# A change to a kernel

A Trainium2 kernel in raw Bass. Each change is traced through the code before it is run; then its result is given, and at the end why.

## The inputs

From the reference program:

~~~python
D_MODEL = 1024
BATCH = 1
SEQ = 512
DEPTH = 2
GRID_W = 64
CTX_LEN = 256
HEAD_DIM = 64
ATTN_HEADS = 8
KV_HEADS = 2
Q_PER_KV = ATTN_HEADS // KV_HEADS
ATTN_WIDTH = ATTN_HEADS * HEAD_DIM
KV_WIDTH = KV_HEADS * HEAD_DIM
WINDOW = 128
BLOCK = 128
FOURIER_GROUPS = 4
FOURIER_GROUP_DIM = 64
FOURIER_WIDTH = FOURIER_GROUPS * FOURIER_GROUP_DIM
CONV_GROUPS = 4
CONV_WIDTH = 256
CONV_TAPS = 3
MIX_WIDTH = ATTN_WIDTH + FOURIER_WIDTH + CONV_WIDTH
PROJ_SIZES = (ATTN_WIDTH, KV_WIDTH, KV_WIDTH, ATTN_WIDTH,
              FOURIER_WIDTH, FOURIER_WIDTH,
              CONV_WIDTH, CONV_WIDTH, CONV_WIDTH, CONV_WIDTH)
PROJ_WIDTH = 2 * ATTN_WIDTH + 2 * KV_WIDTH + 2 * FOURIER_WIDTH + 4 * CONV_WIDTH
ROPE_FREQS = HEAD_DIM // 4
ROPE_BASE = 10000.0
NORM_EPS = 1e-6
A_HEADS = 6
A_PAIRS = ((128, 1), (512, 4), (2048, 16))
B_HEADS = 4
B_QK_DIM = 32
B_V_DIM = 2 * B_QK_DIM
C_HEADS = 6
C_Q_LORA = 256
C_KV_LORA = 128
C_NOPE = 64
C_ROPE = 32
C_V = 64
ROPE_THETA = 10000.0
def setup_inputs(seed=0):
    out = dict(first_inputs(seed))
    for name, value in second_inputs(seed + 1).items():
        if name != "x":
            out[name + "_2"] = value
    return out
def setup_inputs(seed=0):
    import zlib
    import numpy as np
    out = dict(_drawn_inputs(seed))
    spreads = {}
    factors = {'b_mod': 2.918,
     'sink': 8.0,
     'conv_b': 8.0,
     'q_norm_g_2': 8.0,
     'kv_norm_g_2': 8.0,
     'diff_lambda_2': 7.142,
     'subln_g_2': 6.466}
    for name, (base, spread) in spreads.items():
        noise = np.random.default_rng([zlib.crc32(name.encode()), seed]).standard_normal(out[name].shape)
        drawn = base * np.exp(spread * noise) if base else spread * noise
        out[name] = __import__('jax').numpy.asarray(drawn.astype(out[name].dtype))
    for name, factor in factors.items():
        out[name] = (out[name] * factor).astype(out[name].dtype)
    return out
~~~

## The kernel

This version passes the check below. Parts that the changes do not touch are left out, as marked.

~~~python
from contextlib import ExitStack
import numpy as np
import concourse.bass as bass
from concourse import mybir
F32 = mybir.dt.float32
F32R = mybir.dt.float32r
ALU = mybir.AluOpType
ACT = mybir.ActivationFunctionType
AX_X = mybir.AxisListType.X
P = 128
D = 1024
KD = D // P
SEQ, CTX, DEPTH = 512, 256, 2
XT, CT = SEQ // P, CTX // P
TOK = SEQ + CTX
NT = XT + CT
HD = 64
# ... lines 18 to 21 left out
A_HEADS, B_HEADS, C_HEADS = 6, 4, 6
# ... lines 23 to 27 left out
UP_SLOT = 1
TILE = 2048
PIECE = 512
HALF = 1024
ROPE = 32
QC = HD + ROPE
class Signal:
    def __init__(self, nc, ctx, seen, name):
        self.sem = ctx.enter_context(nc.semaphore(name))
        self.seen = seen.setdefault(name, {})
        self.count = 0
    def nth(self, key, by=1):
        self.count += by
        self.seen[key] = self.count
        return by
    def name_latest(self, key):
        self.seen[key] = self.count
    def at(self, key):
        return self.seen.get(key, 1)
    def after(self, key):
        return self.sem, self.at(key)
def _constants():
# ... lines 50 to 65 left out
    c["rot"] = rotation(P, 16)
# ... lines 67 to 93 left out
    pick = np.zeros((2, A_HEADS + B_HEADS), f)
# ... lines 95 to 103 left out
def _program(nc, I, out, seen):
    ctx = ExitStack()
    with ctx:
        base = -(-nc.sbuf_base // 64) * 64
        names = {}
        def at(name, shape, off, dt=F32):
            n = 4 * int(np.prod(shape[1:]))
            assert base + off + n <= nc.sbuf_usable_end, (name, off, n)
            names[name] = (off, n)
            return nc.alloc_sbuf_tensor_at(name, shape, dt, offset=base + off)
        off = 0
        def put(name, shape, dt=F32):
# ... lines 116 to 124 left out
        rot = put("rot", [P, P])
# ... lines 126 to 139 left out
        table = put("table", [BUCKETS + 2, A_HEADS + B_HEADS])
# ... lines 141 to 199 left out
        qr = at("qr", [P, 2, SEQ], names["g_hi"][0] + 4 * C_HEADS * SEQ)
# ... lines 201 to 212 left out
        bq = put("bq", [P, 2 * B_HEADS, SEQ], F32R)
        bk = put("bk", [P, 2 * B_HEADS, SEQ], F32R)
        vb = put("vb", [P, XT, 256])
        strips = put("strips", [P, B_HEADS + A_HEADS - 1, SEQ])
        c_in = at("c_in", [P, XT, 416], names["strips"][0] + 4 * B_HEADS * SEQ)
# ... lines 218 to 223 left out
        vc = at("vc", [P, XT, 384], names["w_lo"][0] + 4 * TILE * UP_SLOT)
        sc2 = [at(f"sc2_{i}", [P, SEQ], names["w_hi"][0] + 4 * (TILE * UP_SLOT + SEQ * i)) for i in range(4)]
        sc2.append(at("sc2_4", [P, SEQ], names["w_lo"][0] + 4 * (TILE * UP_SLOT + XT * 384)))
# ... lines 227 to 238 left out
        rr = at("rr", [A_HEADS + B_HEADS, SEQ + P], uf_at)
        hot = at("hot", [BUCKETS + 2, SEQ + P], uf_at + 4 * (SEQ + P))
        junk = at("junk", [P, D], uf_at)
        ps = ctx.enter_context(nc.psum_tensor("ps", [P, 8, 512], F32))
        ps_flat = ps[:].rearrange("p b n -> p (b n)")
        row = nc.dram_tensor("bias_row", [A_HEADS + B_HEADS, SEQ + P], F32).ap()
        scratch = nc.dram_tensor("bias_rows", [A_HEADS + B_HEADS, P * (SEQ + P)], F32).ap()
# ... lines 246 to 280 left out
        s_mm = Signal(nc, ctx, seen, "mm")
# ... lines 282 to 291 left out
        s_proj = Signal(nc, ctx, seen, "proj")
# ... lines 293 to 300 left out
        s_roped = Signal(nc, ctx, seen, "roped")
        s_rot = Signal(nc, ctx, seen, "rot")
# ... lines 303 to 314 left out
        s_strips = Signal(nc, ctx, seen, "strips")
# ... lines 316 to 374 left out
        def second_tiles(l):
            y = DEPTH + l
            t = []
            for what, *cut in SECOND:
                if what == "up":
                    up = []
                    for k in range(2):
                        w = I["w_uq_2"][l][P * k:P * k + P, :].rearrange("p (h c) -> p h c", h=C_HEADS)
                        for at_col, a, e in ((0, HD, QC), (C_HEADS * ROPE, 0, HD)):
                            o, n = C_HEADS * QC * k + at_col, C_HEADS * (e - a)
                            up.append((lambda r, o=o, n=n: r[:, o:o + n].rearrange("p (h c) -> p h c", h=C_HEADS), w[:, :, a:e]))
                    w = I["w_ukv_2"][l].rearrange("p (h c) -> p h c", h=C_HEADS)
                    for g in range(2):
                        o, n = 2 * C_HEADS * QC + C_HEADS * HD * g, C_HEADS * HD
# ... lines 389 to 441 left out
        def width(what):
            if what[1] == "up":
                return 2 * C_HEADS * (QC + HD)
# ... lines 445 to 455 left out
        consts = [(rot[:], I["rot"]),
# ... lines 457 to 490 left out
                                  out=ao1[:, i, HD * h:HD * h + HD], sink=sinks[:, l * HEADS + h:l * HEADS + h + 1]))
            return u
        def strip(head):
            if head < A_HEADS - 1:
                return strips[:, B_HEADS + head, :]
            if head == A_HEADS - 1:
                return strips_g[:, 1, :]
            return strips[:, head - A_HEADS, :]
        SLOT_ORDER = (3, 0, 2, 1)
        EARLY = 8
        EARLY_AT = (0, 1, 2, 3, 4, 0, 2, 4)
        EARLY_AMONG = ((0, 1), (2,), (3,), (4,), (5,), (6,), (7,), ())
        assert len(EARLY_AT) == EARLY
        def units2():
            def unit(kind, h, i, q, k, v, mask, at_col):
                n = P * (i + 1)
                return dict(kind=kind, head=h, i=i, n=n, q=q[:, P * i:P * i + P], k=k[:, 0:n], vs=[v[:, j, HD * h:HD * h + HD] for j in range(i + 1)],
                            mask=mask[:, 384 - P * i:SEQ], col=at_col + HD * h, second=False, first=False)
            pairs, others = [], []
            for h in range(B_HEADS):
                for i in SLOT_ORDER:
                    two = [unit("b", h, i, bq[:, 2 * h + m, :], bk[:, 2 * h + m, :], vb, strip(A_HEADS + h), 384) for m in range(2)]
                    two[0]["first"], two[1]["second"] = True, True
                    pairs.append(two)
            for h in range(C_HEADS):
                others += [unit("c", h, i, qc[0:QC, h, :], kc[0:QC, h, :], vc, strips_g[:, 0, :], 640) for i in SLOT_ORDER]
            for h in range(A_HEADS):
                others += [unit("a", h, i, qa[:, h, :], ka[:, h // 2, :], va, strip(h), 0) for i in (SLOT_ORDER if h < A_HEADS - 1 else (3, 2, 1, 0))]
            u = [x for two in pairs[:EARLY // 2] for x in two]
            done = 0
            for n, two in enumerate(pairs[EARLY // 2:]):
                upto = (n + 1) * 34 // len(pairs[EARLY // 2:])
                u += two + others[done:upto]
                done = upto
            u += others[done:]
            ranks, seen_heads = [], set()
            for i, x in enumerate(u):
                x["rank"] = None
                if not x["first"]:
                    x["rank"] = len(ranks)
                    ranks.append(i)
                    x["opens"] = (x["kind"], x["head"]) not in seen_heads
                    seen_heads.add((x["kind"], x["head"]))
# ... lines 534 to 540 stand in the diff
        LOADS_FROM = EARLY + N_B + 1
        def probs_of(i):
            return strips[:, B_HEADS + EARLY_AT[i], :] if i < EARLY else sc2[i % N_B]
        LAST = len(RANKS) - 1
        def turns(step):
            i = step - (N_B - 1)
            return UNITS[i]["rank"] if 0 <= i < len(UNITS) else None
        turn_step = {turns(step): step for step in range(STEPS)}
        last_of = {}
        for r, i in enumerate(RANKS):
            last_of[UNITS[i]["kind"], UNITS[i]["head"]] = r
        out_step = {what: turn_step[r + 3] if r + 3 <= LAST else STEPS for what, r in last_of.items()}
        B_DONE = max(out_step["b", h] for h in range(B_HEADS))
        chunk_heads = {k: [("a", 2 * k), ("a", 2 * k + 1)] if k < 3 else [("b", 2 * (k - 3)), ("b", 2 * (k - 3) + 1)] if k < 5
                       else [("c", 2 * (k - 5)), ("c", 2 * (k - 5) + 1)] for k in range(KD)}
        turn_at = {}
        for k in (5, 6, 7, 0, 1, 2):
            e = max(out_step[w] for w in chunk_heads[k])
            if e + 4 < STEPS:
                turn_at[e + 2] = k
        REST = [k for k in (0, 1, 3, 4, 2) if k not in turn_at.values()]
        AB = (4, 6, 1, 3, 4, 6)
        BB = {"bq": (1, 3), "bk": (5, 7)}
        CB = {"kn": (6, 1, 3), "qn": (0, 4, 6)}
        VCB = (2, 1, 3, 5)
        ROTB = (5, 7)
        TURNED = {}
        for step in range(STEPS):
            if turns(step) is not None:
                TURNED["unit", turns(step)] = T_BANKS[len(TURNED) % N_T]
            if step in turn_at:
                TURNED["chunk", turn_at[step]] = T_BANKS[len(TURNED) % N_T]
        def bank_of(y, what, t):
            if what == "h":
                return 2 * (t % 2)
            return 2 * ((t + 2) % 4) if y == DEPTH else 2 * t
        SIDES = (2, 3, 0, 1)
        EARLY1 = 4
        SIDE_STEPS = (10, 14, 18, 22)
        def score_at(i):
            return 0 if i < EARLY1 else 1024 * (i % 2)
        def slots(y):
            return sc, pt, 1024, (2, 1, 2, 4)
        block = ctx.enter_context(nc.Block())
        @block.sync
        def _(sp):
            for n, (what, loads, _) in enumerate(stream):
                if n >= RAW:
                    if stream[n - RAW][0] in FIRST:
# ... lines 590 to 604 left out
                if what == (0, "bc"):
                    sp.wait_ge(s_bias_row.sem, 16)
                    for h in range(A_HEADS + B_HEADS):
# ... lines 608 to 632 left out
        def _(pool):
# ... lines 634 to 655 left out
            for i, what in enumerate(splits):
# ... lines 657 to 661 left out
                if what[1:] == ("o", 0, 0):
                    R = slice(HD, QC)
                    pool.wait_ge(s_kr_parts.sem, s_kr_parts.at(what[0]))
                    pool.wait_ge(s_tile_lo.sem, s_tile_lo.at(splits[i - 1]))
                    pool.tensor_tensor(kc[R, 0, :], qr[R, 1, :], tmp_c[R, 1, :], ALU.add).then_inc(s_kr_all.sem, s_kr_all.nth((what[0], 0)))
# ... lines 667 to 674 left out
        def _(act):
# ... lines 676 to 805 left out
            for l in range(DEPTH):
# ... lines 807 to 810 left out
                def fm(what, c, func, dst, scale=1.0, which=range(parts)):
                    nonlocal n_fm
                    for part in which:
# ... lines 814 to 819 left out
                        act.activation(dst[:, a:a + n], ps[:, b, 0:n], func, scale=scale).then_inc(s_proj.sem, s_proj.nth((l, what, c, part)))
# ... lines 821 to 857 left out
                act.wait_ge(s_roped.sem, s_roped.at((l, 4)))
# ... lines 859 to 877 left out
                act.wait_ge(s_proj.sem, s_proj.at((l, ("ga", 1), 1, parts - 1)))
# ... lines 879 to 996 left out
            for l in range(DEPTH):
# ... lines 998 to 1000 left out
                for t in range(XT):
# ... lines 1002 to 1007 left out
                    act.activation(c_in[:, t, 384:416], ps[:, b, 384:416], ACT.Copy).then_inc(s_proj.sem, s_proj.nth((y, "kr", t)))
# ... lines 1009 to 1022 left out
                for g in range(2):
                    act.wait_ge(s_mm.sem, s_mm.at((y, "bv", 0, g)))
                    act.activation(vb[:, 2 * g:2 * g + 2, :].rearrange("p t c -> p (t c)"), ps[:, 2 * g, :], ACT.Copy).then_inc(s_proj.sem, s_proj.nth((y, "bv", 0, g)))
# ... lines 1026 to 1033 left out
                act.wait_ge(s_bias_rows.sem, 16 * (A_HEADS + B_HEADS))
                def load_strip(h, done):
                    act.dma_start(strip(h), scratch[h, P - 1:P - 1 + P * (SEQ + P - 1)].rearrange(
                        "(p n) -> p n", n=SEQ + P - 1)[:, 0:SEQ]).then_inc(done.sem, done.nth(y, 16))
                for h in range(B_HEADS):
                    load_strip(A_HEADS + h, s_strips_b)
                def a_out(i):
                    act.wait_ge(s_mm.sem, s_mm.at((y, "a", i)))
                    if i < 3:
                        act.activation(qa[0:HD, 2 * i, :], ps[0:HD, AB[i], :], ACT.Copy, scale=-HD ** -0.5).then_inc(s_proj.sem, s_proj.nth((y, "a half", i)))
                        act.activation(qa[HD:P, 2 * i + 1, :], ps[HD:P, AB[i], :], ACT.Copy, scale=-HD ** -0.5).then_inc(s_proj.sem, s_proj.nth((y, "a", i)))
                    else:
                        act.activation(ka[:, i - 3, :], ps[:, AB[i], :], ACT.Copy).then_inc(s_proj.sem, s_proj.nth((y, "a", i)))
                for j in range(3):
                    if j == 2:
                        for i in range(3):
                            act.wait_ge(s_lat.sem, s_lat.at((y, i)))
                            act.activation(cq_hi[:, i, :] if i < 2 else ckv_hi[:], tmp_c[:, i % 2, :], ACT.Copy).then_inc(s_hi.sem, s_hi.nth((y, "c", i)))
                    a_out(2 * j)
                    a_out(2 * j + 1)
                    split_next()
                def exp2(i):
                    u = UNITS[i]
                    p_ = probs_of(i)[:, 0:u["n"]]
                    total = small[:, 1, i % 8:i % 8 + 1] if u["second"] else sums[:, u["sum"]:u["sum"] + 1]
                    act.wait_ge(s_scored.sem, s_scored.at((y, i)))
                    act.activation(p_, p_, ACT.Exp, bias=small[:, 0, i % 8:i % 8 + 1], scale=-1.0,
                                   accum_out=total).then_inc(s_probs.sem, s_probs.nth((y, i)))
                act.wait_ge(s_lam_sums.sem, s_lam_sums.at(y))
                act.activation(lam[:, 2:4], lam[:, 0:2], ACT.Exp).then_inc(s_lam_exp.sem, s_lam_exp.nth(y))
                for i in range(EARLY - 4):
                    exp2(i)
                split_next()
                for t in range(XT):
                    exp2(EARLY - 4 + t)
                    act.wait_ge(s_mm.sem, s_mm.at((y, "av", 1, t)))
                    act.activation(va[:, t, :], ps[:, 2 * t + 1, 0:384], ACT.Copy).then_inc(s_proj.sem, s_proj.nth((y, "av", 1, t)))
                act.activation(qr[HD:QC, 1, :], ps[HD:QC, 2, :], ACT.Copy).then_inc(s_proj.sem, s_proj.nth((y, "kr")))
                act.dma_start(strips_g[:, 0, :], I["causal"]).then_inc(s_causal.sem, s_causal.nth(y, 16))
                for g, n in ((0, P), (1, HD)):
                    act.wait_ge(s_mm.sem, s_mm.at((y, "qr", g)))
                    act.activation(qr[0:n, g, :], ps[0:n, 4 * g, :], ACT.Copy, scale=-QC ** -0.5).then_inc(s_proj.sem, s_proj.nth((y, "qr", g)))
                for what, dst, scale in (("kn", kc, 1.0), ("qn", qc, -QC ** -0.5)):
                    for c in range(3):
# ... lines 1078 to 1086 stand in the diff
                        n = UNITS[RANKS[r]]["n"]
                        act.wait_ge(s_turned.sem, s_turned.at((y, r)))
# ... lines 1089 to 1095 stand in the diff
                    if step == 24:
                        split_next((0,))
                    if step == 26:
                        split_next((1,))
                    if step == B_DONE + 4:
                        root((y, "sub"), 0, 16)
                    if step - 1 in turn_at:
                        k = turn_at[step - 1]
                        act.wait_ge(s_aot.sem, s_aot.at((y, k)))
                        act.activation(g_hi[:, CHUNKS.index(k), :], ps[:, TURNED["chunk", k], :], ACT.Copy).then_inc(s_hi.sem, s_hi.nth((y, "m", k)))
                act.wait_ge(s_mixed.sem, s_mixed.at((y, LAST)))
                for i, w in enumerate(("ln1_g_2", "ln1_b_2")):
                    act.dma_start(ln1[:, i, :], I[w][l].partition_broadcast(P)).then_inc(s_ln.sem, s_ln.nth((y, 1), 16))
                for n, k in enumerate(REST):
                    act.wait_ge(s_aot.sem, s_aot.at((y, k)))
                    act.activation(g_hi[:, CHUNKS.index(k), :], ps[:, n % 4, :], ACT.Copy).then_inc(s_hi.sem, s_hi.nth((y, "m", k)))
                    if n == 1:
                        split_next()
                split_next()
                split_next()
                for t in range(2):
                    root((y, 1, t), t, 1)
                split_next()
                for t in range(2):
                    hi_rows(s_ht, y, "h", t)
                root((y, 1, 2), 2, 1)
                split_next()
                root((y, 1, 3), 3, 1)
                for t in (2, 3):
                    hi_rows(s_ht, y, "h", t)
                for j in range(FC):
                    act.wait_ge(s_mm.sem, s_mm.at((y, "gate", j)))
                    act.activation(tmp_f[:, j % 2, :], ps[:, 2 * ((j + 2) % 4), :], ACT.Silu).then_inc(s_silu.sem, s_silu.nth((y, j)))
                    act.wait_ge(s_glu.sem, s_glu.at((y, j)))
                    act.activation(hid_hi[:, j, :], tmp_f[:, 2 + j % 2, :], ACT.Copy).then_inc(s_hi.sem, s_hi.nth((y, "f", j)))
                    split_next()
                act.wait_ge(s_lo.sem, s_lo.at((y, "f", FC - 1)))
                act.wait_ge(s_hi.sem, s_hi.at((y, "f", FC - 1)))
                for i, w in enumerate(("ln2_g_2", "ln2_b_2")):
                    act.dma_start(ln2[:, i, :], I[w][l].partition_broadcast(P)).then_inc(s_ln.sem, s_ln.nth((y, 2), 16))
                for j in range(FC // 2 - 2):
                    split_next()
# ... lines 1138 to 1149 left out
        def _(pe):
# ... lines 1151 to 1166 left out
            def both_parts(pair, f):
                return f(pair[0]), f(pair[1])
# ... lines 1169 to 1290 left out
            def q0_rows(l, k):
# ... lines 1292 to 1294 left out
                for part, n, a in ((0, SEQ, 0), (1, CTX, SEQ))[0:2 - l]:
# ... lines 1296 to 1299 left out
                    for c in range(2):
                        b = 4 + 2 * part + c if l == 0 else 6 + c
                        if k == 0:
                            pe.wait_ge(*emptied[b])
                            emptied[b] = s_proj.after((l, ("q", 0), c, part))
# ... lines 1305 to 1345 left out
            for l in range(DEPTH):
# ... lines 1347 to 1384 left out
                fm(("q", 1), 0, w, s_proj)
# ... lines 1386 to 1388 left out
                fm(("q", 1), 1, w, s_proj)
                left((l, "q", 1))
                if l == 0:
# ... lines 1392 to 1395 left out
                    pe.matmul(ps[0:A_HEADS + B_HEADS, 6, :], table[:], hot[:, 0:SEQ], start=True, stop=True)
                    pe.matmul(ps[0:A_HEADS + B_HEADS, 7, 0:P], table[:], hot[:, SEQ:SEQ + P], start=True, stop=True).then_inc(s_rr_mm.sem, s_rr_mm.nth(0))
                w = begin((l, "kv"))
                if l == 0:
                    fm(("kv",), 0, w, s_proj, (0, 1))
                    fm(("kv",), 1, w, s_proj, (0, 1))
                else:
                    for part in range(2):
                        n_fm = 4
                        fm(("kv",), 0, w, s_proj, (part,))
                        fm(("kv",), 1, w, s_proj, (part,))
# ... lines 1407 to 1423 left out
                for part, t0, n in ((0, 0, XT), (1, XT, CT)):
                    pe.wait_ge(s_proj.sem, s_proj.at((l, ("kv",), 1, part)))
# ... lines 1426 to 1431 left out
                for what in ("gf", "zc", "bc", "cc", "gc"):
                    w = begin((l, what))
                    for c in range(2):
                        if n_rot < 5:
                            i, b = n_rot, 6 + n_rot % 2
                            pe.wait_ge(*emptied[b])
                            emptied[b] = s_roped.after((l, i))
                            pe.wait_ge(s_proj.sem, s_proj.at((l, ("q", i // 2), i % 2, 0) if i < 4 else (l, ("kv",), 0, 0)))
                            src = q1[:, i, 0:SEQ] if i < 4 else k1[:, 0:SEQ]
                            pe.matmul(ps[:, b, :], rot[:], src, start=True, stop=True).then_inc(s_rot.sem, s_rot.nth((l, i)))
# ... lines 1442 to 1445 left out
                        fm((what,), c, w, s_conv_t if what == "cc" else s_proj)
                    left((l, what))
                for j in range(2):
                    w = begin((l, "ga", j))
                    for c in range(2):
# ... lines 1451 to 1453 left out
                        fm(("ga", j), c, w, s_proj)
# ... lines 1455 to 1549 left out
            for l in range(DEPTH):
# ... lines 1551 to 1587 left out
                for g in range(2):
                    pe.wait_ge(*emptied[2 * g])
                    emptied[2 * g] = s_proj.after((y, "bv", 0, g))
# ... lines 1591 to 1597 left out
                for j in range(3):
                    w = begin((y, "a", j))
                    for c in range(2):
                        i = 2 * j + c
                        fm(AB[i], (y, "a", j), w, c, s_proj.after((y, "a", i)), (y, "a", i))
                    left((y, "a", j))
                    if j == 1:
                        for i, b in enumerate((5, 7, 0, 2)):
                            pe.wait_ge(*emptied[b])
                            emptied[b] = s_lo.after((y, "c", i)) if i < 3 else s_proj.after((y, "kr"))
                            for t in range(XT):
# ... lines 1609 to 1611 left out
                                    m = pe.transpose(ps[:, b, P * t:P * t + P], c_in[:, t, P * i:P * i + P], ident[:])
                                else:
                                    m = pe.transpose(ps[0:QC, b, P * t:P * t + P], c_in[:, t, 416 - QC:416], ident[:])
                            m.then_inc(s_lat_t.sem, s_lat_t.nth((y, i)))
                def score(i):
                    u, b = UNITS[i], S_BANKS[i % N_S]
                    pe.wait_ge(*emptied[b])
                    emptied[b] = s_scored.after((y, i))
                    if u["kind"] == "c":
                        pe.wait_ge(s_roped.sem, s_roped.at((y, 1)))
                        pe.wait_ge(s_kr_all.sem, s_kr_all.at((y, u["head"])))
                        pe.wait_ge(s_proj.sem, s_proj.at((y, "qn", 2, 1)))
                    if u["kind"] == "a":
                        pe.wait_ge(s_padded.sem, s_padded.at(y))
                    pe.matmul(ps[:, b, 0:u["n"]], u["q"], u["k"], start=True, stop=True).then_inc(s_scores.sem, s_scores.nth((y, i)))
                pe.wait_ge(s_b_lo.sem, s_b_lo.at((y, "bk", 1)))
                for kh in range(2):
                    w = both_parts(begin((y, "av", kh)), lambda r: r[:, 0:4 * 384].rearrange("p (k c) -> p k c", k=4))
                    for t in range(XT):
                        if kh == 0:
                            pe.wait_ge(*emptied[2 * t + 1])
                            emptied[2 * t + 1] = s_proj.after((y, "av", 1, t))
                        for k in range(4):
                            need((y, "av", kh), 384 * (k + 1))
                            m = mm3(ps[:, 2 * t + 1, 0:384], both_parts(G, lambda r: r[:, 4 * kh + k, P * t:P * t + P]),
                                    both_parts(w, lambda r: r[:, k, :]), kh == 0 and k == 0, kh == 1 and k == 3)
                        m.then_inc(s_mm.sem, s_mm.nth((y, "av", kh, t)))
                        for i in EARLY_AMONG[XT * kh + t]:
                            score(i)
                    left((y, "av", kh))
                w = begin((y, "up"))
                uq = both_parts(w, lambda r: r[:, 0:2 * C_HEADS * QC].rearrange("p (k c) -> p k c", k=2))
                ukv = both_parts(w, lambda r: r[:, 2 * C_HEADS * QC:2 * C_HEADS * QC + 2 * C_HEADS * HD])
                CQ, CKV = (cq_hi, cq_lo), (ckv_hi, ckv_lo)
                pe.wait_ge(s_lo.sem, s_lo.at((y, "c", 2)))
                def up_q(b, a, n, key):
                    pe.wait_ge(*emptied[b])
                    emptied[b] = s_proj.after((y, *key))
                    for k in range(2):
                        need((y, "up"), C_HEADS * QC * (k + 1))
                        m = mm3(ps[0:n, b, :], both_parts(uq, lambda r: r[:, k, a:a + n]),
                                both_parts(CQ, lambda r: r[:, k, :]), k == 0, k == 1)
# ... lines 1654 to 1659 stand in the diff
                    emptied[b] = s_proj.after((y, "kn", c, 1))
# ... lines 1661 to 1673 stand in the diff
                    emptied[b] = s_proj.after((y, "vc", t))
                    need((y, "up"), 2 * C_HEADS * (QC + HD))
                    mm3(ps[:, b, 0:C_HEADS * HD], both_parts(CKV, lambda r: r[:, P * t:P * t + P]),
                        both_parts(ukv, lambda r: r[:, C_HEADS * HD:2 * C_HEADS * HD]), True, True).then_inc(s_mm.sem, s_mm.nth((y, "vc", t)))
                left((y, "up"))
                def turn_chunk(k, b):
                    pe.wait_ge(*emptied[b])
                    emptied[b] = s_lo.after((y, "m", k))
                    if 3 <= k < 5:
                        pe.wait_ge(s_sub.sem, s_sub.at(y))
                    else:
                        pe.wait_ge(s_o_out.sem, s_o_out.at((y, max(last_of[w] for w in chunk_heads[k]))))
                    for t in range(XT):
                        m = pe.transpose(ps[:, b, P * t:P * t + P], ao[:, t, P * k:P * k + P], ident[:])
                    m.then_inc(s_aot.sem, s_aot.nth((y, k)))
                def mix(r):
                    u, b = UNITS[RANKS[r]], TURNED["unit", r]
                    pe.wait_ge(s_pt.sem, s_pt.at((y, r)))
                    if u["kind"] == "c":
                        pe.wait_ge(s_proj.sem, s_proj.at((y, "vc", XT - 1)))
# ... lines 1694 to 1700 stand in the diff
                        score(step)
                    r = turns(step)
                    if r is not None:
                        i, b = RANKS[r], TURNED["unit", r]
                        if UNITS[i]["second"]:
                            pe.wait_ge(s_paired.sem, s_paired.at((y, i)))
                        else:
                            pe.wait_ge(s_probs.sem, s_probs.at((y, i)))
                        pe.wait_ge(*emptied[b])
                        emptied[b] = s_o_out.after((y, r))
                        for j in range(len(UNITS[i]["vs"])):
                            m = pe.transpose(ps[:, b, P * j:P * j + P], probs_of(i)[:, P * j:P * j + P], ident[:])
                        m.then_inc(s_turned.sem, s_turned.nth((y, r)))
                        if r >= 2:
                            mix(r - 2)
                    if step in turn_at:
                        turn_chunk(turn_at[step], TURNED["chunk", turn_at[step]])
                mix(LAST - 1)
                mix(LAST)
                for n, k in enumerate(REST[:-1]):
                    turn_chunk(k, n % 4)
                for kh in (0, 1):
                    w = both_parts(begin((y, "o", 0, kh)), lambda r: r.rearrange("p (k c) -> p k c", k=4))
                    for t in range(XT):
                        if kh == 0:
                            pe.wait_ge(*emptied[4 + t])
                            emptied[4 + t] = s_resid.after((y, 1, 0, t))
                        for k in range(4):
                            need((y, "o", 0, kh), 512 * (k + 1))
                            if t == 0:
                                pe.wait_ge(s_lo.sem, s_lo.at((y, "m", CHUNKS[4 * kh + k])))
                            m = mm3(ps[:, 4 + t, :], both_parts(G, lambda r: r[:, 4 * kh + k, P * t:P * t + P]),
                                    both_parts(w, lambda r: r[:, k, :]), kh == 0 and k == 0, kh == 1 and k == 3)
                        m.then_inc(s_mm.sem, s_mm.nth((y, "o", 0, t) if kh else (y, "o part", 0, t)))
                        if kh == 0 and t == 0:
                            turn_chunk(REST[-1], (len(REST) - 1) % 4)
                    left((y, "o", 0, kh))
                ws = []
                for t, kh in paired():
                    if len(ws) == kh:
                        ws.append(both_parts(begin((y, "o", 1, kh)), lambda r: r.rearrange("p (k c) -> p k c", k=4)))
                    if kh == 0:
# ... lines 1743 to 1753 left out
                def half_rows(j, half, turned=None):
# ... lines 1755 to 1761 left out
                    for c, key in enumerate(("gate", "ffup")):
# ... lines 1763 to 1767 left out
                        if c == 0 and turned is not None:
# ... lines 1769 to 1812 left out
        def _(dve):
# ... lines 1814 to 1823 left out
            def attend(y, units, second):
# ... lines 1825 to 1834 left out
                def divide(st):
                    i = st - 2
# ... lines 1837 to 1839 left out
                def rows_out(st):
                    i = st - late
# ... lines 1842 to 1850 left out
                for st in range(2, len(units) + late):
                    if EARLY1 <= st < len(units):
                        dve.wait_ge(s_turned.sem, s_turned.at((y, st - n_b)))
                        scored(st)
                    if n_o > 1:
                        rows_out(st)
                    divide(st)
                    if n_o == 1:
                        rows_out(st)
                    second(st)
# ... lines 1861 to 1884 left out
            def summed_in(n):
# ... lines 1886 to 1888 left out
                if n < 6:
                    dve.wait_ge(s_proj.sem, s_proj.at((at_l, tuple(key), c, 1)))
# ... lines 1891 to 1916 left out
                                ALU.add).then_inc(s_mod_in.sem, s_mod_in.nth((0, "row", i)))
# ... lines 1918 to 1920 left out
                    dve.wait_ge(s_mod_in.sem, s_mod_in.at((0, "row", i)))
# ... lines 1922 to 1974 left out
            for l in range(DEPTH):
# ... lines 1976 to 1978 left out
                if l == 0:
# ... lines 1980 to 1983 left out
                    V.tensor_scalar(rr[:], ps_flat[0:A_HEADS + B_HEADS, 6 * 512:6 * 512 + SEQ + P], -1.0, None, ALU.mult).then_inc(s_rr.sem, s_rr.nth(0))
# ... lines 1985 to 2003 left out
                for i in range(5):
                    x_ = q1[:, i, 0:SEQ] if i < 4 else k1[:, 0:SEQ]
                    dve.wait_ge(s_rot.sem, s_rot.at((l, i)))
                    step(V.tensor_tensor(tmp_p[:, i % 2, 0:SEQ], ps[:, 6 + i % 2, :], sin1[:], ALU.mult))
                    step(V.tensor_tensor(x_, x_, cos1[:], ALU.mult))
                    V.tensor_tensor(x_, x_, tmp_p[:, i % 2, 0:SEQ], ALU.add).then_inc(s_roped.sem, s_roped.nth((l, i)))
# ... lines 2010 to 2027 left out
                for c in range(2):
                    for part in range(parts):
                        b, n, a = (n_fm % 4, SEQ, 0) if part == 0 else (4 + n_fm % 2, CTX, SEQ)
                        dve.wait_ge(s_mm.sem, s_mm.at((l, ("cc",), c, part)))
                        dve.wait_ge(s_proj.sem, s_proj.at((l, ("zc",), c, part)))
# ... lines 2033 to 2036 left out
                for c in range(2):
                    if l == 0:
                        weigh(10 + c)
                    dve.wait_ge(s_proj.sem, s_proj.at((l, ("gc",), c, parts - 1)))
# ... lines 2041 to 2078 left out
                def side_lo(st):
                    if st > 0 and st % n_q == 0 and st // n_q + 1 < HEADS:
                        q_lo(st // n_q + 1)
                    if st in (2, 3):
                        mixed_gate(st - 2, 0)
                    if st == 3 and both:
                        mixed_gate(0, 1)
                        mixed_gate(1, 1)
                    if st - 2 in SIDE_STEPS:
                        c = SIDES[SIDE_STEPS.index(st - 2)]
# ... lines 2089 to 2161 left out
            for l in range(DEPTH):
# ... lines 2163 to 2198 left out
                def scored(i):
                    u = UNITS[i]
                    n = u["n"]
                    dve.wait_ge(s_scores.sem, s_scores.at((y, i)))
                    V.tensor_tensor_reduce(probs_of(i)[:, 0:n], ps[:, S_BANKS[i % N_S], 0:n], u["mask"], 1.0, 3.0e38, ALU.add, ALU.min,
                                           small[:, 0, i % 8:i % 8 + 1]).then_inc(s_scored.sem, s_scored.nth((y, i)))
                def pair(i):
                    u = UNITS[i]
                    n, ratio = u["n"], small[:, 2, i % 8:i % 8 + 1]
                    dve.wait_ge(s_probs.sem, s_probs.at((y, i)))
                    step(V.reciprocal(ratio, small[:, 1, i % 8:i % 8 + 1]))
                    step(V.tensor_scalar(ratio, ratio, sums[:, u["sum"]:u["sum"] + 1], lam[:, 4:5], ALU.mult, ALU.mult))
                    V.scalar_tensor_tensor(probs_of(i)[:, 0:n], probs_of(i)[:, 0:n], ratio, probs_of(i - 1)[:, 0:n],
                                           ALU.mult, ALU.add).then_inc(s_paired.sem, s_paired.nth((y, i)))
# ... lines 2213 to 2215 left out
                dve.wait_ge(s_lam_exp.sem, s_lam_exp.at(y))
                step(V.scalar_tensor_tensor(lam[:, 4:5], lam[:, 3:4], lam[:, 2:3], lam_c[:, 0:1], ALU.subtract, ALU.add))
                for i in range(4, EARLY):
                    if i > 4:
                        dve.wait_ge(s_paired.sem, s_paired.at((y, (1, 3, 5)[i - 5])))
                    scored(i)
                    pair(2 * (i - 4) + 1)
                R = slice(HD, QC)
                for g, n in ((0, P), (1, QC)):
                    dve.wait_ge(s_rot.sem, s_rot.at((y, g)))
                    step(V.tensor_tensor(tmp_c[0:n, g, :], ps[0:n, ROTB[g], :], sin2[0:n, :], ALU.mult))
                    V.tensor_tensor(qr[0:n, g, :], qr[0:n, g, :], cos2[0:n, :], ALU.mult).then_inc(s_kr_parts.sem, s_kr_parts.nth(y))
                    dve.wait_ge(s_kr_parts.sem, s_kr_parts.count)
                    for h in range(4 * g, 4 if g == 0 else C_HEADS):
                        own = slice(32 * (h % 4), 32 * (h % 4) + 32)
                        V.tensor_tensor(qc[R, h, :], qr[own, g, :], tmp_c[own, g, :], ALU.add).then_inc(s_roped.sem, s_roped.nth((y, g)))
                def sub_norm(st):
                    o = ao[:, :, 384:640].rearrange("p t (h d) -> p t h d", d=HD)
                    sq = sq_b[:].rearrange("p (t h) d -> p t h d", t=XT)
                    if st == B_DONE + 1:
                        dve.wait_ge(s_o_out.sem, s_o_out.at((y, max(last_of["b", h] for h in range(B_HEADS)))))
                        step(V.tensor_tensor(sq, o, o, ALU.mult))
                    if st == B_DONE + 2:
                        step(V.tensor_reduce(ssq[:, 0:16], sq_b[:], AX_X, ALU.add))
                        V.tensor_scalar(ssq[:, 0:16], ssq[:, 0:16], 1.0 / HD, 1e-5, ALU.mult, ALU.add).then_inc(s_var.sem, s_var.nth((y, "sub")))
                    if st == B_DONE + 6:
                        inverse((y, "sub"), 0, 16)
                        step(V.tensor_scalar(rstd[:, 0:16], rstd[:, 0:16], lam_c[:, 1:2], None, ALU.mult))
                        r = rstd[:, 0:16].rearrange("p (t h) -> p t h", t=XT).unsqueeze(3).broadcast_to((P, XT, B_HEADS, HD))
                        step(V.tensor_tensor(o, o, r, ALU.mult))
                    if st == B_DONE + 7:
                        g = subln[:].unsqueeze(1).unsqueeze(1).broadcast_to((P, XT, B_HEADS, HD))
                        V.tensor_tensor(o, o, g, ALU.mult).then_inc(s_sub.sem, s_sub.nth(y))
                def rows_out2(r):
                    u = UNITS[RANKS[r]]
                    if u["kind"] == "b":
                        step(V.reciprocal(recips[:, u["sum"]:u["sum"] + 1], sums[:, u["sum"]:u["sum"] + 1]))
                    elif u["opens"]:
                        a = u["sum"] - u["i"]
                        dve.wait_ge(s_probs.sem, s_probs.at((y, RANKS[last_of[u["kind"], u["head"]]])))
                        step(V.reciprocal(recips[:, a:a + XT], sums[:, a:a + XT]))
                    dve.wait_ge(s_mixed.sem, s_mixed.at((y, r)))
# ... lines 2258 to 2263 stand in the diff
                            dve.wait_ge(s_paired.sem, s_paired.at((y, st - N_B + 1)))
                        elif st >= EARLY + N_B:
                            dve.wait_ge(s_turned.sem, s_turned.at((y, UNITS[st - N_B]["rank"])))
                        if u["kind"] == "c":
                            dve.wait_ge(s_causal.sem, s_causal.at(y))
# ... lines 2269 to 2278 stand in the diff
                        dve.wait_ge(s_kr_all.sem, s_kr_all.at((y, C_HEADS - 1)))
                        lo_part(g_lo[:, CHUNKS.index(k), :], ps[:, TURNED["chunk", k], :], g_hi[:, CHUNKS.index(k), :], (y, "m", k), (y, "m", k))
                assert B_DONE + 7 < STEPS
                for r in range(LAST - 2, LAST + 1):
                    rows_out2(r)
                for n, k in enumerate(REST):
                    lo_part(g_lo[:, CHUNKS.index(k), :], ps[:, n % 4, :], g_hi[:, CHUNKS.index(k), :], (y, "m", k), (y, "m", k))
                def residual(n, ch, t, key, bank, counted=True):
                    dve.wait_ge(s_mm.sem, s_mm.at(key))
                    x_ = res[:, t, 512 * ch:512 * ch + 512]
                    V.scalar_tensor_tensor(x_, x_, ALPHA, ps[:, bank, :], ALU.mult, ALU.add).then_inc(s_resid.sem, s_resid.nth((y, n, ch, t)))
                    if counted:
                        dve.wait_ge(s_resid.sem, s_resid.at((y, n, ch, t)))
                        step(V.bn_stats(bn[:, t, ch, :], x_))
                def statistics(n, t):
                    step(V.bn_aggr(mean_var[:, t, :], bn[:, t, :, :].rearrange("p c s -> p (c s)")))
                    V.tensor_scalar(ssq[:, t:t + 1], mean_var[:, t, 1:2], LN_EPS, None, ALU.add).then_inc(s_var.sem, s_var.nth((y, n, t)))
                def norm(n, w, done, t):
                    dve.wait_ge(s_ln.sem, s_ln.at((y, n)))
                    if (n, l) == (2, DEPTH - 1) and t < XT - 1:
                        dve.wait_ge(s_root.sem, s_root.at((y, n, t)))
                        step(V.scalar_tensor_tensor(res[:, t, :], res[:, t, :], centre[:, t, 1:2], w[:, 0, :], ALU.add, ALU.mult))
                    else:
                        step(V.scalar_tensor_tensor(res[:, t, :], res[:, t, :], mean_var[:, t, 0:1], w[:, 0, :], ALU.subtract, ALU.mult))
                    inverse((y, n, t), t, 1)
                    if (n, l, t) == (2, DEPTH - 1, XT - 1):
                        for half in range(2):
                            c = slice(512 * half, 512 * half + 512)
                            V.scalar_tensor_tensor(res[:, t, c], res[:, t, c], rstd[:, t:t + 1], w[:, 1, c], ALU.mult,
                                                   ALU.add).then_inc(done.sem, done.nth((y, t, half)))
                    else:
                        V.scalar_tensor_tensor(res[:, t, :], res[:, t, :], rstd[:, t:t + 1], w[:, 1, :], ALU.mult,
                                               ALU.add).then_inc(done.sem, done.nth((y, t)))
                for t in range(XT):
                    residual(1, 0, t, (y, "o", 0, t), 4 + t)
                for t in range(XT):
                    residual(1, 1, t, (y, "o", 1, t), 4 + t)
                    statistics(1, t)
                    if t == 2:
                        lo_rows(y, "h", 1)
                    norm(1, ln1, s_normed, t)
                    if t == 1:
# ... lines 2321 to 2366 left out
~~~

## The check

Each version is built for the chip and then run in the instruction-level simulator with its race detector on. The run must end, and the outputs must be finite and agree with the reference within bounds. A version can fail by a data race, a semaphore race, a deadlock, NaN or inf, wrong values, a read of memory that it has not written, or a refusal by the build. The simulator fills memory that was never written with NaN and refuses most reads of bytes that still belong to an earlier tile.

## Change 1, to the kernel above

~~~diff
--- before.py
+++ after.py
@@ -534,7 +534,7 @@
                 x["sum"] = 4 * (dict(a=0, b=A_HEADS, c=A_HEADS + B_HEADS)[x["kind"]] + x["head"]) + x["i"]
             return u, ranks
         N_S, N_T, N_B, N_P = 3, 5, 5, 3
-        S_BANKS, T_BANKS = (0, 4, 6), (2, 1, 3, 5, 7)
+        S_BANKS, T_BANKS = (4, 6, 0), (2, 1, 3, 5, 7)
         UNITS, RANKS = units2()
         STEPS = len(UNITS) + N_B - 1
         FROM = N_B
@@ -1078,9 +1078,13 @@
                         act.wait_ge(s_mm.sem, s_mm.at((y, what, c)))
                         for g in range(2):
                             act.activation(dst[0:HD, 2 * c + g, :], ps[HD * g:HD * g + HD, CB[what][c], :], ACT.Copy, scale=scale).then_inc(s_proj.sem, s_proj.nth((y, what, c, g)))
-                act.wait_ge(s_mm.sem, s_mm.at((y, "vc", XT - 1)))
-                for t in range(XT):
+                def vc_out(t):
+                    act.wait_ge(s_mm.sem, s_mm.at((y, "vc", t)))
                     act.activation(vc[:, t, :], ps[:, VCB[t], 0:384], ACT.Copy).then_inc(s_proj.sem, s_proj.nth((y, "vc", t)))
+                exp2(EARLY)
+                exp2(EARLY + 1)
+                for t in range(XT - 1):
+                    vc_out(t)
                 for step in range(FROM, STEPS):
                     r = turns(step)
                     if r is not None:
@@ -1089,7 +1093,9 @@
                         if r >= N_P:
                             act.wait_ge(s_mixed.sem, s_mixed.at((y, r - N_P)))
                         act.activation(pt2[r % N_P][:, 0:n], ps[:, TURNED["unit", r], 0:n], ACT.Copy).then_inc(s_pt.sem, s_pt.nth((y, r)))
-                    if EARLY <= step < len(UNITS):
+                    if step == FROM:
+                        vc_out(XT - 1)
+                    if EARLY + 2 <= step < len(UNITS):
                         exp2(step)
                     if LOADS_FROM <= step < LOADS_FROM + A_HEADS:
                         load_strip(step - LOADS_FROM, s_strips)
@@ -1654,6 +1660,11 @@
                     return m
                 for g, n in ((0, P), (1, HD)):
                     up_q(4 * g, P * g, n, ("qr", g)).then_inc(s_mm.sem, s_mm.nth((y, "qr", g)))
+                def turn_rope(g, n):
+                    pe.wait_ge(*emptied[ROTB[g]])
+                    emptied[ROTB[g]] = s_roped.after((y, g))
+                    pe.wait_ge(s_proj.sem, s_proj.at((y, "qr", g)))
+                    pe.matmul(ps[0:n, ROTB[g], :], rot[0:n, 0:n], qr[0:n, g, :], start=True, stop=True).then_inc(s_rot.sem, s_rot.nth((y, g)))
                 for c in range(3):
                     b = CB["kn"][c]
                     pe.wait_ge(*emptied[b])
@@ -1661,13 +1672,12 @@
                     need((y, "up"), 2 * C_HEADS * QC + C_HEADS * HD)
                     mm3(ps[:, b, :], both_parts(ukv, lambda r: r[:, P * c:P * c + P]), both_parts(CKV, lambda r: r[:]),
                         True, True).then_inc(s_mm.sem, s_mm.nth((y, "kn", c)))
-                for g, n in ((0, P), (1, QC)):
-                    pe.wait_ge(*emptied[ROTB[g]])
-                    emptied[ROTB[g]] = s_roped.after((y, g))
-                    pe.wait_ge(s_proj.sem, s_proj.at((y, "qr", g)))
-                    pe.matmul(ps[0:n, ROTB[g], :], rot[0:n, 0:n], qr[0:n, g, :], start=True, stop=True).then_inc(s_rot.sem, s_rot.nth((y, g)))
+                    if c > 0:
+                        turn_rope(*((0, P), (1, QC))[c - 1])
                 for c in range(3):
                     up_q(CB["qn"][c], C_HEADS * ROPE + P * c, P, ("qn", c, 1)).then_inc(s_mm.sem, s_mm.nth((y, "qn", c)))
+                for i in range(EARLY, EARLY + 2):
+                    score(i)
                 for t in range(XT):
                     b = VCB[t]
                     pe.wait_ge(*emptied[b])
@@ -1694,7 +1704,7 @@
                     for j, v in enumerate(u["vs"]):
                         m = pe.matmul(ps[:, b, 0:HD], pt2[r % N_P][:, P * j:P * j + P], v, start=j == 0, stop=j == len(u["vs"]) - 1)
                     m.then_inc(s_mixed.sem, s_mixed.nth((y, r)))
-                for i in range(EARLY, EARLY + N_S):
+                for i in range(EARLY + 2, EARLY + N_S):
                     score(i)
                 for step in range(FROM, STEPS):
                     if EARLY + N_S <= step < len(UNITS):
@@ -2258,6 +2268,10 @@
                     V.tensor_scalar(ao[:, u["i"], u["col"]:u["col"] + HD], ps[:, TURNED["unit", r], 0:HD], recips[:, u["sum"]:u["sum"] + 1], None,
                                     ALU.mult).then_inc(s_o_out.sem, s_o_out.nth((y, r)))
                 for st in range(EARLY, STEPS):
+                    if turns(st) is not None and turns(st) >= 3:
+                        rows_out2(turns(st) - 3)
+                    if EARLY <= st - 2 < len(UNITS) and UNITS[st - 2]["second"]:
+                        pair(st - 2)
                     if st < len(UNITS):
                         u = UNITS[st]
                         if st >= EARLY + N_B and UNITS[st - N_B]["first"]:
@@ -2269,10 +2283,6 @@
                         if u["kind"] == "a":
                             dve.wait_ge(s_strips.sem, s_strips.at(y))
                         scored(st)
-                    if EARLY <= st - 2 < len(UNITS) and UNITS[st - 2]["second"]:
-                        pair(st - 2)
-                    if turns(st) is not None and turns(st) >= 3:
-                        rows_out2(turns(st) - 3)
                     sub_norm(st)
                     if st - 2 in turn_at:
                         k = turn_at[st - 2]
~~~

### Trace

1. Hunks in order.
   - `S_BANKS` rotates to (4, 6, 0).
   - ACT: the single wait on `vc` XT-1 becomes a wait per t. `exp2(8)` and `exp2(9)` move ahead of it, and `vc_out(3)` follows the copy of step FROM=5. In-loop `exp2` starts at 10.
   - PE: the rope matmuls (banks 5 and 7) run after kn c=1 and c=2. `score(8)` and `score(9)` move ahead of the four vc matmuls, leaving only `score(10)` after them.
   - DVE: `rows_out2` and `pair` run before `scored` in each trip.

2. Banks. Units 0..7 now take banks 4,6,0,4,6,0,4,6. `score(0)` and `score(1)` wait on `emptied[4]` and `emptied[6]`, which are the copies (a,4) and (a,5). ACT issues both before any `exp2`. `score(2)` takes bank 0, whose release is the latent's low part. up_q of qr takes bank 0 after scored(5) and bank 4 after scored(6). kn 0 takes bank 6 after scored(7). DVE does all of these in its 4..7 loop, which needs no kn result. Every reuse passes `pe.wait_ge(*emptied[b])`, so the rotation introduces no bank conflict.

3. Rope. `turn_rope(0, P)` waits on `s_proj.at((y, "qr", 0))`, and bank 5 waits on av (1,2). `turn_rope(1, QC)` reads qr rows 64..95, which ACT wrote under (y,"kr"). That copy is issued before the (y,"qr",1) copy on the same ACT counter, so the wait on "qr",1 covers it. ACT performs both qr copies before it waits on kn. No cycle arises, and both bank releases are kept.

4. Are units 8 and 9 legal this early? Twelve pairs remain and the first group is `two + others[0:2]`, so units 8 and 9 are kind b (head 1, i=3, n=512), while 10 and 11 are kind c. Their operands are bq and bk, covered by the earlier PE wait on `s_b_lo` (bk,1). `score(8)` takes S_BANKS[2]=0 after the copy (qn,0,1), and `score(9)` takes bank 4 after (qn,1,1). ACT makes those copies before `exp2(8)`. The operands and banks are in order.

5. Where do the scores of units 8 and 9 land? `probs_of(8)` is `sc2[8 % 5]` = sc2[3], and `probs_of(9)` is sc2[4]. The placement lines are:
   - `names["w_hi"][0] + 4 * (TILE * UP_SLOT + SEQ * i)`: for i=3 this is w_hi slot 1, columns 1536..2047.
   - `names["w_lo"][0] + 4 * (TILE * UP_SLOT + XT * 384)`: sc2_4 is w_lo slot 1, columns 1536..2047.

   These are the slots that UP_SLOT names for the "up" tile. The split's slot arithmetic is left out, but the name and the old ACT wait for all vc matmuls before writing the overlaid vc agree with it.

6. Layout of the "up" tile. uq has k=0 at 0..575 and k=1 at 576..1151. The ukv parts start at `2 * C_HEADS * QC + C_HEADS * HD * g`, so g=0 is 1152..1535 and g=1 is 1536..1919. The vc matmuls read `ukv[:, C_HEADS * HD:2 * C_HEADS * HD]`, which is tile columns 1536..1919, in both high and low parts through `both_parts(ukv, ...)`.

7. Is the early vc copy safe on its own? vc[t] occupies w_lo slot 1 columns 384t..384t+383, so all of vc covers 0..1535. Those columns held uq and the kn weights. PE read them before vc matmul 0, and the Trainium skill's tensor engine page states that matmuls complete in program order. The wait on (y,"vc",t) therefore covers them, and the v weights at 1536 and above are not touched. This suspicion closes.

8. Does the same reasoning protect the sc2 writes? The DVE sequence for st=8 is: turns(8) is unit 4, whose rank is None, so there is no `rows_out2`. st-2=6 is below EARLY, so there is no `pair`. `st >= EARLY + N_B` is false, so there is no slot wait. Kind b brings no causal or strips wait. Then `scored(8)` does only `dve.wait_ge(s_scores.sem, s_scores.at((y, i)))` and writes 512 columns of sc2_3. The same holds at st=9 for sc2_4; turns(9) is rank 2, below 3.
   Previously `score(8)` was issued after vc matmul 3, so its completion implied that all v weights had been read. Now PE issues `score(8)`, `score(9)`, then vc t=0..3. The increment of `s_scores` for unit 8 comes before every vc matmul.

9. Is some other edge present? DVE's preceding work waits on `s_rot`, which comes from the rope matmuls, earlier still. The vc matmuls wait on `emptied[2]`, [1], [3] and [5]: kr, kn 1, kn 2 and roped (y,0). None waits on scored(8), and scored(8) waits on none of them. ACT's `exp2(8)` also rewrites sc2_3 after scored(8), again before `vc_out(0)`. So PE's reads of w_hi columns 1536..1919 and DVE's writes there are unordered, and likewise w_lo with unit 9. If the writes land first, the v projection is computed from scores or probabilities.

10. Deadlock by the DVE reorder? At st=11, `pair(9)` needs exp2(9), which runs before ACT's loop. `rows_out2(0)` needs mix(0), issued at PE step 9, before `score(11)`. In general `rows_out2` and `pair` in trip st need only PE and ACT steps up to st-1, which need scores up to st-1. An opening c or a unit at j is output at about st=j+8, while its head's last unit is at most about j+7. `vc_out(3)` waits only on a matmul already issued and follows the turned(0) copy; bank 5 is next used for rank 3. No cycle appears.

11. Weighing. Banks, rope order and the DVE reorder hold. The fault is the early `score(8)` and `score(9)`, which release DVE into sc2_3 and sc2_4 over the v weights still to be read by PE. It exists on every schedule as a missing order, so the race detector should meet it before any comparison of values; wrong values would be the consequence. The remaining doubt is the unseen slot arithmetic. The forecast is a data race on w_hi and w_lo slot 1.

Verdict before the run: it fails with a data race (chance of passing: 6 in 100).

### Result

The version failed with a data race.

~~~text
RaceCondition: Single-core race (core 0)
WRITE(sc2_3_146) without proper synchronization with prior op READ(w_hi_50) which is PE instruction #4231, but this WRITE is only synchronized with PE instructions through #4221.
Prior Instruction I-9496 :  PE Matmult out=[dt.float32@ps_set+1536:[[4096, 128], [1, 384]]] in=[dt.float32r@w_hi_50_set+3584:[[4096, 128], [1, 384]], dt.float32r@ckv_hi_126_set+256:[[512, 128], [1, 128]]] start_tensor_calc=False stop_tensor_calc=True tile_size=(128, 128) tile_position=(0, 0)  update:S[mm]++1
Current Instruction I-17896 : DVE TENSOR_TENSOR_REDUCE_ADD_MIN wait:S[scores]>=89 out=[dt.float32@sc2_3_146_set:[[512, 128], [1, 512]], dt.float32@small_65_set:[[24, 128], [1, 1]]] in=[dt.float32@ps_set:[[4096, 128], [1, 512]], dt.float32@strips_134_set+512:[[4608, 128], [1, 512]], 300000000000000000000000000000000000000, 1] isa_opcode=174 verify=True op_name=TENSOR_TENSOR_REDUCE_ADD_MIN rd1_en=True subdim=0 shape=CustomDveShape.TTSS imm2=0.0 row=2 perf_max=0 stateful=False 
~~~

## Trying a fix

Step 9 found this. The write is unit 8's: bank 0 into sc2_3. The unordered read, w_hi_50+3584 into bank 3, is vc t=2 on column 1536 of slot 1. Units 8 and 9 need buffers off the v weights; the mapping in `probs_of` is the one place to change.

~~~diff
--- before.py
+++ after.py
@@ -541,5 +541,5 @@
         LOADS_FROM = EARLY + N_B + 1
         def probs_of(i):
-            return strips[:, B_HEADS + EARLY_AT[i], :] if i < EARLY else sc2[i % N_B]
+            return strips[:, B_HEADS + EARLY_AT[i], :] if i < EARLY else sc2[(i - EARLY) % N_B]
         LAST = len(RANKS) - 1
         def turns(step):
~~~

Units 8 and 9 land in w_hi slot 1, columns 0..1023, whose uq weights the qr and qn matmuls read before `score(8)`. Units 10, 11 and 12 take sc2_2, sc2_3 and sc2_4, and their scores follow every vc matmul. Reuse still lies N_B units apart, so the slot waits keep their meaning. What remains is a left-out line that names sc2 by the old order, or another fault hidden by this race. Chance of passing: 85 in 100.

The patched version passed the check.

The run confirms that the new mapping clears the race with both early scores kept; nothing of the change is given up and no wait is added. That cures the fault. It proves no hunk alone, and the patched version was not run on a chip. "the one place to change" is too strong: DVE could also wait on the `s_mm` count of the last vc matmul before `scored(8)` and `scored(9)`, at the cost of their overlap with those matmuls.

## Why change 1 failed

An engine's wait orders it only after the work that its semaphore count covers. The increment of `score(8)` covers the PE matmuls issued before it, because matmuls complete in program order, as the Trainium skill's tensor engine page says. In the passing kernel those included every vc matmul, so the overlay was safe.

A chip is exposed too (not run): its engines synchronize only through semaphores, so scores can replace weights still to be read.

The trace in hindsight. The forecast was right. Steps 5, 6, 8 and 9 decided it, and they hold. Step 5 rested on left-out slot arithmetic; the column of the read in the message settles it for the high half. The companion race of unit 9 with `w_lo` (`sc2_4`) is likely but not named by the message; in the patched version unit 9 writes `sc2[1]`, so it is gone. Step 10's absence of a cycle, partly argued with "about", is supported by the patched version, which keeps the DVE reorder and passes.

To carry over. When an instruction is issued earlier on its engine, check what its semaphore used to imply about overlaid bytes that are now read later: work out which ring slot the released write takes, and whether every read of those columns still precedes the increment or is ordered before the write by another wait.
